# Rework of the layer-0 opening: input loads, row statistics, modulated hidden tiles and the first query products on a shared event schedule

A Trainium2 kernel in Tile, reviewed for correctness before it was run.

## The reference

~~~python
import jax, jax.numpy as jnp
from jax import lax
import numpy as np
D_MODEL = 1024
BATCH = 1
SEQ = 1024
DEPTH = 2
GRID_W = 64
CTX_LEN = 256
HEAD_DIM = 64
N_Q_HEADS = 16
N_KV_HEADS = 4
Q_PER_KV = N_Q_HEADS // N_KV_HEADS
D_ATTN = N_Q_HEADS * HEAD_DIM
D_KV = N_KV_HEADS * HEAD_DIM
D_LRU = D_MODEL
LRU_BLOCKS = 16
LRU_BLOCK = D_LRU // LRU_BLOCKS
CONV_W = 4
CONV_PAD_LEFT = 2
LRU_C = 8.0
ROPE_THETA = 10000.0
Q_BLOCK = 128
EPS = 1e-6
D_IN = 2 * D_ATTN + 2 * D_KV + 2 * D_LRU + 2 * D_MODEL
kernel_name = "hybrid_gqa_rglru_dit_trunk"
def rmsnorm(u, g):
    u32 = u.astype(jnp.float32)
    y = u32 * lax.rsqrt(jnp.mean(u32 * u32, axis=-1, keepdims=True) + EPS)
    return (y * g.astype(jnp.float32)).astype(u.dtype)
def modulation(cond, w_mod, b_mod):
    m = jax.nn.silu(cond) @ w_mod + b_mod
    shift, scale, gate = jnp.split(m, 3, axis=-1)
    if cond.ndim == 2:
        shift, scale, gate = shift[:, None, :], scale[:, None, :], gate[:, None, :]
    return shift, scale, gate
def split_proj(p):
    sizes = (D_ATTN, D_KV, D_KV, D_ATTN, D_LRU, D_LRU, 2 * D_MODEL)
    points = [sum(sizes[:i + 1]) for i in range(len(sizes) - 1)]
    return jnp.split(p, points, axis=-1)
def axial_rope(u, rows, cols):
    half = HEAD_DIM // 2
    quarter = half // 2
    freqs = ROPE_THETA ** (-jnp.arange(quarter, dtype=jnp.float32) / quarter)
    def rot(seg, pos):
        ang = pos.astype(jnp.float32)[:, None] * freqs
        cos = jnp.cos(ang)[None, :, None, :]
        sin = jnp.sin(ang)[None, :, None, :]
        s = seg.astype(jnp.float32)
        s1, s2 = s[..., :quarter], s[..., quarter:]
        return jnp.concatenate([s1 * cos - s2 * sin, s2 * cos + s1 * sin], axis=-1)
    out = jnp.concatenate([rot(u[..., :half], rows), rot(u[..., half:], cols)], axis=-1)
    return out.astype(u.dtype)
def gqa(q, k, v):
    s = jnp.einsum('bqkgd,bskd->bkgqs', q, k).astype(jnp.float32)
    p = jax.nn.softmax(s, axis=-1).astype(v.dtype)
    return jnp.einsum('bkgqs,bskd->bqkgd', p, v)
def latent_attention(q, k_all, v_all):
    B, n = q.shape[0], q.shape[1]
    nb = n // Q_BLOCK
    qb = q.reshape(B, nb, Q_BLOCK, N_KV_HEADS, Q_PER_KV, HEAD_DIM).swapaxes(0, 1)
    o = lax.map(lambda qblk: gqa(qblk, k_all, v_all), qb)
    return o.swapaxes(0, 1).reshape(B, n, D_ATTN)
def centred_conv(u, w, b):
    n = u.shape[1]
    up = jnp.pad(u, ((0, 0), (CONV_PAD_LEFT, CONV_W - 1 - CONV_PAD_LEFT), (0, 0)))
    out = up[:, 0:n] * w[0]
    for j in range(1, CONV_W):
        out = out + up[:, j:j + n] * w[j]
    return out + b
def block_diag(u, w):
    ub = u.reshape(u.shape[:-1] + (LRU_BLOCKS, LRU_BLOCK))
    return jnp.einsum('bnhi,hij->bnhj', ub, w).reshape(u.shape)
def lru_coeffs(u, w_gates, b_gates, lam):
    u32 = u.astype(jnp.float32)
    r = jax.nn.sigmoid(block_diag(u32, w_gates[0].astype(jnp.float32)) + b_gates[0].astype(jnp.float32))
    i = jax.nn.sigmoid(block_diag(u32, w_gates[1].astype(jnp.float32)) + b_gates[1].astype(jnp.float32))
    log_a = -LRU_C * r * jax.nn.softplus(-lam.astype(jnp.float32))
    a = jnp.exp(log_a)
    b = jnp.sqrt(-jnp.expm1(2.0 * log_a)) * (i * u32)
    return a, b
def _scan_combine(left, right):
    a1, b1 = left
    a2, b2 = right
    return a1 * a2, a2 * b1 + b2
def linear_scan(a, b, h0, reverse):
    if h0 is not None:
        idx = -1 if reverse else 0
        b = b.at[:, idx].add(a[:, idx] * h0)
    _, h = lax.associative_scan(_scan_combine, (a, b), reverse=reverse, axis=1)
    return h
def lru_branch(u_ctx, u_lat, conv_w, conv_b, w_gates, b_gates, lam, need_ctx):
    uc = centred_conv(u_ctx, conv_w, conv_b)
    ul = centred_conv(u_lat, conv_w, conv_b)
    h_ctx_dirs, h_lat_dirs = [], []
    for d, rev in enumerate((False, True)):
        a_c, b_c = lru_coeffs(uc, w_gates[d], b_gates[d], lam[d])
        h_c = linear_scan(a_c, b_c, None, rev)
        h_end = h_c[:, 0] if rev else h_c[:, -1]
        a_l, b_l = lru_coeffs(ul, w_gates[d], b_gates[d], lam[d])
        h_lat_dirs.append(linear_scan(a_l, b_l, h_end, rev))
        h_ctx_dirs.append(h_c)
    y_lat = (h_lat_dirs[0] + h_lat_dirs[1]).astype(u_lat.dtype)
    y_ctx = (h_ctx_dirs[0] + h_ctx_dirs[1]).astype(u_ctx.dtype) if need_ctx else None
    return y_ctx, y_lat
def merge_branches(o_attn, g_attn, o_lru, g_lru, g_merge, w_a_out, w_b_out, w_out):
    ya = (o_attn * jax.nn.silu(g_attn)) @ w_a_out
    yb = (o_lru * jax.nn.silu(g_lru)) @ w_b_out
    gma, gmb = jnp.split(g_merge, 2, axis=-1)
    return (jax.nn.sigmoid(gma) * ya + jax.nn.sigmoid(gmb) * yb) @ w_out
def setup_inputs(seed: int = 0) -> dict:
    key = jax.random.key(seed)
    ks = jax.random.split(key, 20)
    def nrm(k, shape, s):
        return jax.random.normal(k, shape, jnp.float32) * s
    a0 = jax.random.uniform(ks[14], (DEPTH, 2, D_LRU), jnp.float32, minval=0.9, maxval=0.999)
    return {
        "x": nrm(ks[0], (BATCH, SEQ, D_MODEL), 1.0),
        "c": nrm(ks[1], (BATCH, D_MODEL), 1.0),
        "ctx": nrm(ks[2], (BATCH, CTX_LEN, D_MODEL), 1.0),
        "c_ctx": nrm(ks[3], (D_MODEL,), 1.0),
        "norm_g": 1.0 + nrm(ks[4], (DEPTH, D_MODEL), 0.05),
        "w_mod": nrm(ks[5], (DEPTH, D_MODEL, 3 * D_MODEL), 0.5 * D_MODEL ** -0.5),
        "b_mod": nrm(ks[6], (DEPTH, 3 * D_MODEL), 0.01),
        "w_in": nrm(ks[7], (DEPTH, D_MODEL, D_IN), D_MODEL ** -0.5),
        "q_norm_g": 1.0 + nrm(ks[8], (DEPTH, HEAD_DIM), 0.05),
        "k_norm_g": 1.0 + nrm(ks[9], (DEPTH, HEAD_DIM), 0.05),
        "conv_w": nrm(ks[10], (DEPTH, CONV_W, D_LRU), CONV_W ** -0.5),
        "conv_b": nrm(ks[11], (DEPTH, D_LRU), 0.01),
        "lru_gate_w": nrm(ks[12], (DEPTH, 2, 2, LRU_BLOCKS, LRU_BLOCK, LRU_BLOCK), LRU_BLOCK ** -0.5),
        "lru_gate_b": nrm(ks[13], (DEPTH, 2, 2, D_LRU), 0.01),
        "lru_lambda": jnp.log(a0) - jnp.log1p(-a0),
        "w_a_out": nrm(ks[15], (DEPTH, D_ATTN, D_MODEL), D_ATTN ** -0.5),
        "w_b_out": nrm(ks[16], (DEPTH, D_LRU, D_MODEL), D_LRU ** -0.5),
        "w_out": nrm(ks[17], (DEPTH, D_MODEL, D_MODEL), D_MODEL ** -0.5),
    }
def reference(x, c, ctx, c_ctx, norm_g, w_mod, b_mod, w_in, q_norm_g, k_norm_g, conv_w, conv_b,
              lru_gate_w, lru_gate_b, lru_lambda, w_a_out, w_b_out, w_out):
    B, n, _ = x.shape
    L = ctx.shape[1]
    ROWS = n // GRID_W
    rows = jnp.broadcast_to(jnp.arange(ROWS)[:, None], (ROWS, GRID_W)).reshape(-1)
    cols = jnp.broadcast_to(jnp.arange(GRID_W)[None, :], (ROWS, GRID_W)).reshape(-1)
    scale = HEAD_DIM ** -0.5
    for l in range(DEPTH):
        need_ctx = l < DEPTH - 1
        sh_l, sc_l, gt_l = modulation(c, w_mod[l], b_mod[l])
        sh_c, sc_c, gt_c = modulation(c_ctx, w_mod[l], b_mod[l])
        h_lat = rmsnorm(x, norm_g[l]) * (1.0 + sc_l) + sh_l
        h_ctx = rmsnorm(ctx, norm_g[l]) * (1.0 + sc_c) + sh_c
        q_l, k_l, v_l, ga_l, u_l, gb_l, gm_l = split_proj(h_lat @ w_in[l])
        q_c, k_c, v_c, ga_c, u_c, gb_c, gm_c = split_proj(h_ctx @ w_in[l])
        q_l = axial_rope(rmsnorm(q_l.reshape(B, n, N_Q_HEADS, HEAD_DIM), q_norm_g[l]), rows, cols) * scale
        k_l = axial_rope(rmsnorm(k_l.reshape(B, n, N_KV_HEADS, HEAD_DIM), k_norm_g[l]), rows, cols)
        v_l = v_l.reshape(B, n, N_KV_HEADS, HEAD_DIM)
        k_c = rmsnorm(k_c.reshape(B, L, N_KV_HEADS, HEAD_DIM), k_norm_g[l])
        v_c = v_c.reshape(B, L, N_KV_HEADS, HEAD_DIM)
        k_all = jnp.concatenate([k_c, k_l], axis=1)
        v_all = jnp.concatenate([v_c, v_l], axis=1)
        o_lat = latent_attention(q_l, k_all, v_all)
        lru_c, lru_l = lru_branch(u_c, u_l, conv_w[l], conv_b[l], lru_gate_w[l], lru_gate_b[l],
                                  lru_lambda[l], need_ctx)
        x = x + gt_l * merge_branches(o_lat, ga_l, lru_l, gb_l, gm_l, w_a_out[l], w_b_out[l], w_out[l])
        if need_ctx:
            q_c = rmsnorm(q_c.reshape(B, L, N_Q_HEADS, HEAD_DIM), q_norm_g[l]) * scale
            o_ctx = gqa(q_c.reshape(B, L, N_KV_HEADS, Q_PER_KV, HEAD_DIM), k_c, v_c).reshape(B, L, D_ATTN)
            ctx = ctx + gt_c * merge_branches(o_ctx, ga_c, lru_c, gb_c, gm_c, w_a_out[l], w_b_out[l], w_out[l])
    return x
_drawn_inputs = setup_inputs
def setup_inputs(seed=0):
    import zlib
    import numpy as np
    out = dict(_drawn_inputs(seed))
    spreads = {}
    factors = {'ctx': 6.576,
     'c_ctx': 3.161,
     'norm_g': 3.872,
     'b_mod': 5.01,
     'q_norm_g': 8.0,
     'k_norm_g': 8.0,
     'conv_b': 8.0,
     'lru_gate_b': 8.0}
    for name, (base, spread) in spreads.items():
        noise = np.random.default_rng([zlib.crc32(name.encode()), seed]).standard_normal(out[name].shape)
        drawn = base * np.exp(spread * noise) if base else spread * noise
        out[name] = __import__('jax').numpy.asarray(drawn.astype(out[name].dtype))
    for name, factor in factors.items():
        out[name] = (out[name] * factor).astype(out[name].dtype)
    return out
~~~

## The kernel before

This version passed the check below.

Parts that the change does not touch are left out, as marked.

~~~python
import heapq
import itertools
from contextlib import ExitStack
import numpy as np
import concourse.bass as bass
import concourse.tile as tile
from concourse import mybir
from concourse._compat import with_exitstack
import concourse._compat as _compat
def _warn_once_fixed(msg, *args, **kwargs):
    pass
_compat.warn_once_per_call_stack = _warn_once_fixed
_compat.log.warn_once_per_call_stack = _warn_once_fixed
try:
    import concourse.bass as _b
    _b.log.warn_once_per_call_stack = _warn_once_fixed
except Exception:
    pass
F32 = mybir.dt.float32
F32R = mybir.dt.float32r
AF = mybir.ActivationFunctionType
OP = mybir.AluOpType
AX = mybir.AxisListType
PSUM = bass.MemoryType.PSUM
DRAM = bass.MemoryType.DRAM
D = 1024
SEQ = 1024
CTX = 256
TOK = SEQ + CTX
DEPTH = 2
KT = 8
EPS = 1e-6
Q0, K0, V0, GA0, U0, GB0, GMA0, GMB0 = 0, 8, 10, 12, 20, 28, 36, 44
CH = {"L0": (256, 512), "L1": (768, 512), "C": (0, 256)}
PC = {}
# ... lines 36 to 40 left out
PW = _n
def r32(ap):
    return ap.bitcast(F32)
class Timeline:
    def __init__(self):
        self.now, self.n, self.heap, self.due, self.late = 0.0, 0, [], None, set()
    def at(self, delay, fn, late=False):
        self.n += 1
        base = self.now if self.due is None else self.due
        heapq.heappush(self.heap, (base + delay, self.n, fn))
        if late:
            self.late.add(self.n)
    def step(self):
        self.due, _, fn = heapq.heappop(self.heap)
        fn()
        self.due = None
    def pump(self):
        while self.heap and self.heap[0][0] <= self.now:
            self.step()
    def fill(self, gen):
        for _ in gen:
            self.pump()
    def drain(self, keep_late=False):
        kept = []
        while self.heap:
# ... lines 66 to 72 left out
def trunk_kernel(ctx: ExitStack, tc: tile.TileContext, xT, cc, par, wmod, win, wgate, wo,
                 rope_c, rope_s, out):
    nc = tc.nc
    V, S, G, DMA = nc.vector, nc.scalar, nc.gpsimd, nc.sync
    ctx.enter_context(tc.manual_schedule(engines={mybir.EngineType.PE}))
    tl = Timeline()
    const = ctx.enter_context(tc.tile_pool(name="const", bufs=1))
    wpool = ctx.enter_context(tc.tile_pool(name="wts", bufs=2))
    hpool = ctx.enter_context(tc.tile_pool(name="hid", bufs=1))
    ring = ctx.enter_context(tc.tile_pool(name="ring", bufs=1))
    psum = ctx.enter_context(tc.tile_pool(name="psum", bufs=1, space=PSUM))
    dram = ctx.enter_context(tc.tile_pool(name="scratch", bufs=1, space=DRAM))
    def ptile(tag, name):
        tag = "s" if tag == "g" else tag
        bufs = {"s": 6, "av": 2}[tag]
        return psum.tile([128, 512], F32, name=name, tag=tag, bufs=bufs)
    banks = {"order": ["g"], "i": 0}
    def use_banks(*tags):
        banks["order"], banks["i"] = tags, 0
    def gbank(name):
        banks["i"] += 1
        return ptile(banks["order"][banks["i"] % len(banks["order"])], name)
    def mix(name):
        return ring.tile([128, 1286], F32, name=name, tag="mix", bufs=4)
    def sm(name, dt=F32):
        return ring.tile([128, 512], dt, name=name, tag="sm", bufs=3)
    def mm(o, a, b, start, stop, cost=None):
        n = 1
        for d in b.shape[1:]:
# ... lines 102 to 112 left out
    par_sb = const.tile([128, DEPTH, PW], F32, name="par")
    gate_c, lam_c = PC["gate_b"][0], PC["lam"][0]
    DMA.dma_start(par_sb[:, :, 0:gate_c + 16], par[:, :, 0:gate_c + 16])
    cc_sb = const.tile([128, KT, 2], F32, name="cc")
    DMA.dma_start(cc_sb, cc)
    ones = const.tile([128, 1], F32, name="ones")
    V.memset(ones, 1.0)
    sel32 = const.tile([128, 32], F32, name="sel32")
# ... lines 121 to 123 left out
    ones32 = const.tile([128, 32], F32, name="ones32")
    V.memset(ones32, 1.0)
    ident = const.tile([128, 128], F32, name="ident")
# ... lines 127 to 129 left out
    sel4 = const.tile([128, 2], F32, name="sel4")
# ... lines 131 to 138 left out
    csp = const.tile([128, KT, 32], F32, name="csp")
    V.memset(csp, 0.0)
    V.tensor_scalar(csp[:, :, 0:2], cs, 0.5, None, op0=OP.mult)
    for l in range(DEPTH):
        gq8[l] = const.tile([128, 1], F32, name=f"gq8{l}")
# ... lines 144 to 150 left out
    def recurrent_consts(l):
        lam = p(l, "lam", 0, 16)
        t = sm("spt")[:, 0:96].rearrange("p (a b) -> p a b", a=6)
        V.tensor_scalar(t[:, 1], lam, -1.0, None, op0=OP.mult)
        V.tensor_max(t[:, 0], lam, t[:, 1])
        S.activation(t[:, 1], t[:, 0], AF.Exp, scale=-1.0)
        V.tensor_scalar(t[:, 2], t[:, 1], 2.0, None, op0=OP.add)
        V.reciprocal(t[:, 3], t[:, 2])
# ... lines 159 to 164 left out
        V.scalar_tensor_tensor(t[:, 4], t[:, 4], 2.0, t[:, 2], op0=OP.mult, op1=OP.mult)
        V.tensor_scalar(t[:, 5], lam, -1.0, 0.0, op0=OP.mult, op1=OP.max)
        V.tensor_add(t[:, 4], t[:, 4], t[:, 5])
        sp = const.tile([128, 2, 16], F32, name=f"sp{l}")
# ... lines 169 to 171 left out
        hb = const.tile([128, 32], F32, name=f"hgb{l}")
        V.tensor_scalar(hb, p(l, "gate_b", 0, 32), 0.5, None, op0=OP.mult)
        hgb[l] = hb
    def split(dst_hi, dst_lo, src, hi_eng="v", lo_eng="v"):
# ... lines 176 to 179 left out
        else:
            S.activation(dst_hi, src, AF.Copy)
        (V if lo_eng == "v" else G).tensor_sub(dst_lo, src, r32(dst_hi))
    def gm_order(l):
        rest = [o + t for t in range(8) for o in (GMB0, GMA0)]
        order, last = rest[:1], rest.pop()
        rest = rest[1:]
        for i in range(22):
            t = max(0, int((i - 1) / 2.44 + 0.49))
            if round(2.44 * t + 1) == i and t < 8:
                order.append(GA0 + t)
            else:
                order.append(rest.pop(0))
        assert not rest and len(order) == 23
        return order + [last]
    seq = []
    for l in range(DEPTH):
        seq += [win[l, Q0 + t] for t in range(8)] + [win[l, K0 + t] for t in range(2)]
        for t in range(8):
            seq += [win[l, U0 + t], win[l, GB0 + t]]
        seq += [win[l, o] for o in gm_order(l)]
        for half in range(2):
            for i in (1, 0, 2):
                seq += [wo[l, i, j] for j in range(8)]
    raws, ready, pos = {}, {}, [0]
    weng = ["a"]
    def w_load(i):
        if i < len(seq) and i not in raws:
            raws[i] = []
            for h in range(2):
                raw = wpool.tile([128, 4, 128], F32, name="wraw", tag="wraw", bufs=3)
                DMA.dma_start(raw.rearrange("p k n -> p (k n)"), seq[i][:, 512 * h:512 * h + 512])
                raws[i].append(raw)
    def w_split(i):
        if i < len(seq) and i not in ready:
            w_load(i)
            hi = wpool.tile([128, KT, 128], F32R, name="whi", tag="whi")
            lo = wpool.tile([128, KT, 128], F32R, name="wlo", tag="wlo")
            for h, raw in enumerate(raws[i]):
                split(hi[:, 4 * h:4 * h + 4], lo[:, 4 * h:4 * h + 4], raw, weng[0], "v")
            ready[i] = hi, lo
    def w_next():
        i = pos[0]
        pos[0] += 1
        w_split(i)
        return i, ready[i]
    def w_ahead(i):
        w_split(i + 1)
        tl.at(3.5, lambda: w_load(i + 2))
    def gemm(ps, w, h, n):
        hi, lo = w
        xh, xl = h
        for k in range(KT):
            mm(ps[:, :n], hi[:, k], xh[:, k, :n], k == 0, False)
            mm(ps[:, :n], hi[:, k], xl[:, k, :n], False, False)
            mm(ps[:, :n], lo[:, k], xh[:, k, :n], False, k == KT - 1)
            yield
    def gemm_tile(h, chs, evac):
        i, w = w_next()
        w_ahead(i)
        for c in chs:
            ps = gbank("gps")
            yield from gemm(ps, w, h[c], CH[c][1])
            evac(c, ps)
    mods = {}
    def mod_start(l):
        mods[l] = [const.tile([128, 24, 2], F32, name=f"m{l}"), None, None]
    def mod_done(l, i, n, ps):
        m = mods[l][0]
        V.tensor_add(m[:, i:i + n], ps[:, 0:2 * n].rearrange("p (j s) -> p j s", s=2),
                     p(l, "b_mod", i, n)[:, :, None].to_broadcast([128, n, 2]))
        if 8 <= i < 16:
            if mods[l][1] is None:
                mods[l][1] = const.tile([128, 8, 2], F32, name=f"ma{l}")
            V.scalar_tensor_tensor(mods[l][1][:, i - 8:i - 8 + n], m[:, i:i + n], 1.0,
                                   p(l, "norm_g", i - 8, n)[:, :, None].to_broadcast([128, n, 2]),
                                   op0=OP.add, op1=OP.mult)
        if i + n == 24:
            gt = mods[l][2] = const.tile([128, 8, 2], F32, name=f"mg{l}")
            V.tensor_scalar(gt, m[:, 16:24], 0.5, None, op0=OP.mult)
    def mod_half(ps, half, wm, n):
        for k in range(4):
            mm(ps[32 * k:32 * k + 32, :n], csp[:, 4 * half + k], wm[:, k], half == 0, half == 1, 0.215 * n / 512)
    def modulation(l, b, half, wm, box):
        if half == 0:
            box["ps"] = ptile("s", "modps")
        mod_half(box["ps"], half, wm, 512)
        tl.pump()
        if half == 1:
            mod_turn(l, 4 * b, 4, box["ps"], 1.0)
    def mod_turn(l, i, n, ps, wait):
        row = sm("mrow")
        S.activation(row[:, 0:n * 128], ps[:, 0:n * 128], AF.Copy)
        def turn():
            pt = ptile("s", "modpt")
            for j in range(n):
                mm(pt[:, 2 * j:2 * j + 2], row[:, j * 128:(j + 1) * 128], sel4, True, True, 0.2)
            mod_done(l, i, n, pt)
        tl.at(wait, turn)
    def modulation_side(l, blocks):
        for hb in [2 * b + i for b in blocks for i in range(2)]:
            wms = []
            for half in range(2):
                wm = mix("wm")[:, 0:1024].rearrange("p (k n) -> p k n", k=4)
                DMA.dma_start(wm, wmod[l, half * 512:half * 512 + 512, hb * 256:(hb + 1) * 256]
                              .rearrange("(k p) n -> p k n", p=128))
                wms.append(wm)
                for _ in range(3):
                    yield
            for _ in range(4):
                yield
            ps = ptile("av", "modps")
            for half in range(2):
                mod_half(ps, half, wms[half], 256)
            mod_turn(l, 2 * hb, 2, ps, 3.0)
            for _ in range(4):
                yield
    HS = {"L0": ("h0", "h1"), "L1": ("h2", "h3"), "C": ("c0", "c1")}
    H = {}
    def htile(tag, n):
        return hpool.tile([128, KT, n], F32R, name=tag, tag=tag, bufs=1)
    sqa = {}
    def sq_add(work, c, j, x):
        n = CH[c][1]
        if j == 0:
            sqa[c] = hpool.tile([128, 512], F32, name="sqa", tag=HS[c][0], bufs=1)
            S.activation(sqa[c][:, :n], x, AF.Square)
        else:
            sq = sm("sq")
            S.activation(sq[:, :n], x, AF.Square)
            V.tensor_add(sqa[c][:, :n], sqa[c][:, :n], sq[:, :n])
    def rsqrt_small(ss, scale, t):
        V.tensor_scalar(t[:, 1], ss, scale, EPS, op0=OP.mult, op1=OP.add)
        S.activation(t[:, 2], t[:, 1], AF.Sqrt)
        V.reciprocal(t[:, 3], t[:, 2])
# ... lines 315 to 317 left out
    def norm_chunk(l, c, xs, gap):
        off, n = CH[c]
        nt = n // 128
        st = 1 if c == "C" else 0
        box = {}
        def sums():
            box["ss"] = ptile("av", "ssn")
            for j in range(nt):
                mm(box["ss"][:, j:j + 1], sqa[c][:, j * 128:(j + 1) * 128], ones, True, True)
            t = const.tile([128, 4, 4], F32, name="rst", tag="rst", bufs=2)
            rsqrt_small(box["ss"][:, :nt], 1.0 / D, t[:, :, :nt])
            box["r"] = t
            tl.at(2.5, bcast)
        def bcast():
            box["rb"] = ptile("av", "rb")
            for j in range(nt):
                mm(box["rb"][:, j * 128:(j + 1) * 128],
                   box["r"][:, 0, j:j + 1].to_broadcast([128, 128]), ident, True, True)
            H[c] = htile(HS[c][0], n), htile(HS[c][1], n)
            for k in range(KT):
                tl.at(0.5 + k * gap, lambda k=k: make(k))
        def make(k):
            a, m = mods[l][1], mods[l][0]
            hi, lo = H[c]
            xn = sm("xn")
            V.scalar_tensor_tensor(xn[:, :n], xs[:, k, :n], a[:, k, st:st + 1], box["rb"][:, :n],
                                   op0=OP.mult, op1=OP.mult)
            S.activation(hi[:, k], xn[:, :n], AF.Identity, bias=m[:, k, st:st + 1])
            V.scalar_tensor_tensor(lo[:, k], xn[:, :n], m[:, k, st:st + 1], r32(hi[:, k]),
                                   op0=OP.add, op1=OP.subtract)
        return sums
    def dtile(l, name, shape):
        return dram.tile(shape, F32, name=f"{name}_{l}")
    def och_of(l):
        return ("L0", "L1") if l == DEPTH - 1 else ("L0", "C", "L1")
    ALL = ("L0", "C", "L1")
    class Group:
        def __init__(self, l, tiles, g, chs, store, name):
            self.l, self.tiles, self.g, self.chs, self.store = l, tiles, g, chs, store
            self.qg, self.work = {}, None
            self.parts, self.sq = [chs], {}
            self.o0 = 0 if "C" in chs else CTX
            self.n = TOK - self.o0
            self.rows = [dtile(l, f"{name}{t}", [2, 2, self.n]) for t in tiles]
        def evac(self, i, c, ps):
            off, n = CH[c]
            if i not in self.qg:
                self.qg[i] = mix("qg")
            S.activation(self.qg[i][:, off:off + n], ps[:, :n], AF.Copy, scale=self.g)
            part = next(p_ for p_ in self.parts if c in p_)
            o = min(CH[x][0] for x in part)
            if (i, o) not in self.sq:
                self.sq[i, o] = self.work().tile([128, TOK], F32, name="sqq", tag="sqq") if self.work else mix("sqq")
            S.activation(self.sq[i, o][:, off - o:off - o + n], ps[:, :n], AF.Square)
            if c == part[-1]:
                tl.at(7.0, lambda: self.sums(i, part, o))
        def sums(self, i, part, o):
            sq, w = self.sq.pop((i, o)), sum(CH[c][1] for c in part) // 4
            ss = ptile("av", "ssq")
            for x in range(4):
                mm(ss[32 * x:32 * x + 32, :w], sel32, sq[:, x * w:x * w + w], True, True, 0.05 + 0.43 * w / 1024)
            row = sm("qrow")
            S.activation(row[:, :w], ss[:, :w], AF.Copy)
            def put():
                for e in range(2):
                    dst = self.rows[i][0, e, o - self.o0:o - self.o0 + 4 * w]
                    DMA.dma_start(dst.rearrange("(x w) -> x w", x=4), row[e:128:32, :w])
            tl.at(1.2, put)
            if part is self.parts[-1]:
                tl.at(4.0, lambda: self.norm(i))
        def norm(self, i):
            nx = self.n // 64
            flat = [self.rows[i][x].rearrange("e n -> (e n)").rearrange("(p x) -> p x", p=128) for x in range(2)]
            ss = const.tile([128, 20], F32, name="ssc", tag="ssc", bufs=2)[:, :nx]
            DMA.dma_start(ss, flat[0])
            def root():
                t = const.tile([128, 4, 20], F32, name="rst", tag="rstq", bufs=2)[:, :, :nx]
                rsqrt_small(ss, 1.0 / 64, t)
                tl.at(2.6, lambda: DMA.dma_start(flat[1], t[:, 0]))
                d = 5.0
                for c in self.chs:
                    tl.at(d, lambda c=c: self.spread(i, c))
                    d += 1.6 if c == "C" else 3.2
            tl.at(2.5, root)
        def spread(self, i, c):
            off, n = CH[c]
            o = off - self.o0
            rb = self.work().tile([128, 512], F32, name="rb", tag="rb", bufs=3)
            for e in range(2):
                DMA.dma_start(rb[64 * e:64 * e + 64, :n],
                              self.rows[i][1, e:e + 1, o:o + n].to_broadcast([64, n]))
            tl.at(3.0, lambda: self.apply(i, c, rb))
        def apply(self, i, c, rb):
            work = self.work()
            off, n = CH[c]
            a = self.qg[i][:, off:off + n]
            if c != "C":
                o = off - CTX
                rc, rs = work.rope
                sh = work.tile([128, 512], F32, name="sh", tag="sh")
                V.stream_shuffle(sh, a, [(i_ + 16) % 32 for i_ in range(32)])
                t1 = work.tile([128, 512], F32, name="t1", tag="t1")
# ... lines 420 to 423 left out
            f = work.tile([128, 512], F32, name="qf", tag="qf")
            V.tensor_mul(f[:, :n], rb[:, :n], a[:, :n])
            hl = work.tile([128, 2, 512], F32R, name="qhl", tag="qhl")
            split(hl[:, 0, :n], hl[:, 1, :n], f[:, :n])
            self.store(self.tiles[i], c, hl)
        def products(self, i, chs, w):
            for c in chs:
                ps = gbank("qps")
                yield from gemm(ps, w, H[c], CH[c][1])
                self.evac(i, c, ps)
    LD = {}
    def layer_dram(l):
# ... lines 436 to 441 left out
        d["za"] = {(t, c): dtile(l, f"za{t}{c}", [128, CH[c][1]]) for t in range(8) for c in och}
        d["ls"] = {(t, c): dtile(l, f"ls{t}{c}", [4, 512] if c == "C" else [2, 4, 512]) for t in range(8) for c in och}
        d["l"] = {(t, c): dtile(l, f"l{t}{c}", [2, CH[c][1]]) for t in range(8) for c in och}
        d["gm"] = {(t, c): dtile(l, f"gm{t}{c}", [128, CH[c][1]]) for t in range(16) for c in och}
    def make_groups(l):
        d = LD[l]
        def store_k(t, c, hl):
            off, n = CH[c]
            DMA.dma_start(d["k"][t][:, :, off:off + n].rearrange("s p n -> p s n"), r32(hl[:, :, :n]))
        def store_q(t, c, hl):
            n = CH[c][1]
            DMA.dma_start(d["q"][t, c].rearrange("s p n -> p s n"), r32(hl[:, :, :n]))
        gs = [Group(l, (2 * i, 2 * i + 1), gq8[l], och_of(l), store_q, "rq") for i in range(4)]
        gs.append(Group(l, (0, 1), p(l, "kg"), ALL, store_k, "rk"))
        return gs
    def first_products(g):
        g.parts = [[c for c in g.chs if c != "L1"], ["L1"]]
        i0, w0 = w_next()
        w_split(i0 + 1)
        tl.at(3.5, lambda: w_load(i0 + 2))
        yield from g.products(0, [c for c in g.chs if c != "L1"], w0)
        i1, w1 = w_next()
        yield from g.products(1, [c for c in g.chs if c != "L1"], w1)
        yield "half"
        yield from g.products(0, ["L1"], w0)
        w_ahead(i1)
        yield from g.products(1, ["L1"], w1)
    for l in range(DEPTH):
        layer_dram(l)
    groups = make_groups(0)
    first = first_products(groups[0])
    def weave(a, b, rate):
        for i, x in enumerate(a):
            if i > 24 and int(i * rate) != int((i - 1) * rate):
                next(b, None)
            yield x
        yield from b
    def take_half(gen):
        for x in gen:
            if x == "half":
                return
            yield
    use_banks("g", "s")
    with tc.tile_pool(name="prep", bufs=1, reuse_waits="tile") as work:
        xs, arrive, scaled = {}, {}, set()
        mod_start(0)
        blocks = (0, 2, 1, 3)
        def load_x(c, k):
            off, n = CH[c]
            if c not in xs:
                xs[c] = work.tile([128, KT, n], F32, name="xs" + c)
            DMA.dma_start(xs[c][:, k:k + 4], xT[:, k:k + 4, off:off + n])
        def load_wm(i):
            wm = work.tile([128, 4, 512], F32, name="wm", tag="wm", bufs=4)
            r0, c0 = (i % 2) * 512, blocks[i // 2] * 512
            DMA.dma_start(wm, wmod[0, r0:r0 + 512, c0:c0 + 512].rearrange("(k p) n -> p k n", p=128))
            xs[i] = wm
        def scale_rows(c):
            n = CH[c][1]
            nt = n // 128
            box = {}
            def sums():
                for j in range(KT):
                    sq_add(work, c, j, xs[c][:, j])
                tl.at(5.0 if c != "C" else 3.5, sums2)
            def sums2():
                ss = ptile("av", "ssn")
                for j in range(nt):
                    mm(ss[:, j:j + 1], sqa[c][:, j * 128:(j + 1) * 128], ones, True, True)
                t = box["t"] = const.tile([128, 4, 4], F32, name="rst", tag="rst", bufs=2)
                rsqrt_small(ss[:, :nt], 1.0 / D, t[:, :, :nt])
                tl.at(2.5, bcast)
            def bcast():
                rb = ptile("av", "rb")
                for j in range(nt):
                    mm(rb[:, j * 128:(j + 1) * 128],
                       box["t"][:, 0, j:j + 1].to_broadcast([128, 128]), ident, True, True)
                for k in range(KT):
                    scaled.add(c)
                    if c == "L1":
                        tl.at(0.5 + 1.4 * k, lambda k=k: late(k, rb))
                    else:
                        V.tensor_mul(xs[c][:, k], xs[c][:, k], rb[:, :n])
            def late(k, rb):
                V.tensor_mul(xs[c][:, k], xs[c][:, k], rb[:, :n])
                modulate(c, k, 1)
            return sums
        def modulate(c, k0, nk=4):
            assert c in scaled
            n = CH[c][1]
            if k0 == 0:
                H[c] = htile(HS[c][0], n), htile(HS[c][1], n)
            hi, lo = H[c]
            st = 1 if c == "C" else 0
            a, m = mods[0][1], mods[0][0]
            for k in range(k0, k0 + nk):
                S.activation(hi[:, k], xs[c][:, k], AF.Identity, scale=a[:, k, st:st + 1], bias=m[:, k, st:st + 1])
                xn = mix("xn")[:, :n]
                V.tensor_scalar(xn, xs[c][:, k], a[:, k, st:st + 1], m[:, k, st:st + 1], op0=OP.mult, op1=OP.add)
                V.tensor_sub(lo[:, k], xn, r32(hi[:, k]))
        clock, tl.now = 2.5, 2.5
        for what in (0, 1, 2, "L0", 3, 4, 5, "C", 6, 7, "w", "L1"):
            if isinstance(what, int):
                clock += 3.3
                load_wm(what)
                arrive[what] = clock
            elif what == "w":
                w_split(0)
                clock += 1.9
            else:
                for k in (0, 4):
                    load_x(what, k)
                clock += 3.3 if what == "C" else 6.6
                arrive[what] = clock
                tl.n += 1
                heapq.heappush(tl.heap, (clock, tl.n, scale_rows(what)))
        box = {}
        for i in range(8):
            tl.now = max(tl.now, arrive[i])
            modulation(0, blocks[i // 2], i % 2, xs[i], box)
            if i == 5:
                tl.at(0.0, lambda: modulate("L0", 0))
        tl.at(1.0, lambda: modulate("C", 0))
        tl.at(1.2, lambda: modulate("L0", 4))
        tl.at(4.0, lambda: modulate("C", 4))
        tl.now += 2.0
        tl.fill(take_half(first))
        tl.drain()
    x_src = {c: (lambda j, c=c: xT[:, j, CH[c][0]:CH[c][0] + CH[c][1]]) for c in CH}
    for l in range(DEPTH):
        last = l == DEPTH - 1
        och = och_of(l)
        dd = LD[l]
        with tc.tile_pool(name="qk", bufs=2, reuse_waits="tile") as work:
            class Work:
                tile = staticmethod(work.tile)
            rc = work.tile([128, SEQ], F32, name="rc", bufs=1)
            DMA.dma_start(rc, rope_c)
            rs = work.tile([128, SEQ], F32, name="rs", bufs=1)
            DMA.dma_start(rs, rope_s)
            Work.rope = rc, rs
            for g in groups:
                g.work = lambda: Work
            wvh = work.tile([128, KT, 256], F32R, name="wvh", bufs=1)
            wvl = work.tile([128, KT, 256], F32R, name="wvl", bufs=1)
            def load_wv(i, k):
                wvr = sm("wvr")
                DMA.dma_start(wvr, win[l, V0 + i][:, 512 * k:512 * k + 512])
                cs_ = slice(i * 128, (i + 1) * 128)
                def f():
                    split(wvh[:, 4 * k:4 * k + 4, cs_], wvl[:, 4 * k:4 * k + 4, cs_],
                          wvr.rearrange("p (k n) -> p k n", k=4), "g", "v")
                tl.at(3.0, f)
            for i in range(2):
                for k in range(2):
                    tl.at(30.0 + 10.0 * (2 * i + k), lambda i=i, k=k: load_wv(i, k))
            if l == 0:
                tl.at(10.0, recurrent_params)
            tl.at(20.0, lambda: recurrent_consts(l))
            tl.fill(first)
            for g in groups[1:]:
                for i in range(2):
                    wi, w = w_next()
                    w_ahead(wi)
                    tl.fill(g.products(i, g.chs, w))
            def values():
                for tt in (2, 3, 4, 5, 0, 1, 6, 7, 8, 9):
                    c = "C" if tt < 2 else ("L0" if tt < 6 else "L1")
                    o = tt * 128 - CH[c][0]
                    xh, xl = H[c]
                    ps = gbank("vps")
                    for k in range(KT):
                        sh, sl = xh[:, k, o:o + 128], xl[:, k, o:o + 128]
                        mm(ps[:, :256], sh, wvh[:, k], k == 0, False)
                        mm(ps[:, :256], sh, wvl[:, k], False, False)
                        mm(ps[:, :256], sl, wvh[:, k], False, k == KT - 1)
                        if k % 2:
                            yield
                    st = work.tile([128, 4, 2, 64], F32R, name="vst", tag="vst")
                    pv = ps[:, :256].rearrange("p (h d) -> p h d", d=64)
                    S.activation(st[:, :, 0], pv, AF.Copy)
                    V.tensor_sub(st[:, :, 1], pv, r32(st[:, :, 0]))
                    DMA.dma_start(dd["v"][:, :, tt].rearrange("h p (s d) -> p h s d", s=2), r32(st))
            tl.fill(values())
            tl.drain()
        use_banks("g", "av")
        with tc.tile_pool(name="lru", bufs=1, reuse_waits="tile") as work:
            sp = sp4[l]
            class Lru:
                def __init__(self, t):
                    self.t, self.left = t, len(ALL)
                    self.gw = work.tile([128, 4, 64], F32, name="gw", bufs=2)
                    for h in (slice(0, 64), slice(64, 128)):
                        DMA.dma_start(self.gw[h], wgate[l, t][h, :, h])
                    self.up = mix("up")
                    G.memset(self.up[:, 0:2], 0.0)
                    G.memset(self.up[:, 258:261], 0.0)
                    G.memset(self.up[:, 1285:1286], 0.0)
                    self.g2 = None
                def wt(self, name, bufs=1, dt=F32):
                    return work.tile([128, TOK], dt, name=name, tag=name, bufs=bufs)
# ... lines 643 to 649 left out
                def conv(self):
                    t, up = self.t, self.up
                    cw = [p(l, "conv_w", j * 8 + t) for j in range(4)]
                    c0 = work.tile([128, 1283], F32, name="c0", tag="c0")
                    S.activation(c0, up[:, 0:1283], AF.Identity, scale=cw[0], bias=p(l, "conv_b", t))
                    V.scalar_tensor_tensor(c0, up[:, 1:1284], cw[1], c0, op0=OP.mult, op1=OP.add)
                    V.scalar_tensor_tensor(c0, up[:, 2:1285], cw[2], c0, op0=OP.mult, op1=OP.add)
# ... lines 657 to 662 left out
                    self.tg = [[self.wt(f"tr{d}"), self.wt(f"ti{d}", 2)] for d in range(2)]
                    self.todo = ["C", "L0", "L1"]
                    tl.at(20.0 if last else 24.0, self.gate)
                def exchange(self, a, b):
# ... lines 667 to 669 left out
                def gate(self):
                    c = self.todo.pop(0)
                    off, n = CH[c]
                    ps = [ptile("s", "gtps") for _ in range(4)]
                    for gi in range(2):
                        for h in range(2):
                            rows = slice(64 * h, 64 * h + 64)
                            for d in range(2):
                                o = 64 * (h ^ d)
                                mm(ps[2 * gi + d][o:o + 64, :n], self.gw[rows, 2 * d + gi], self.uc[rows, off:off + n],
                                   True, True, 0.03 + 0.245 * n / 512)
                    for gi in range(2):
                        for d in range(2):
                            dg = 2 * d + gi
                            S.activation(self.tg[d][gi][:, off:off + n], ps[2 * gi + d][:, :n], AF.Tanh, scale=0.5,
                                         bias=hgb[l][:, dg * 8 + self.t:dg * 8 + self.t + 1])
                    if self.todo:
# ... lines 687 to 689 left out
                def coeffs(self):
# ... lines 691 to 700 left out
                    def gated(d):
                        i = co[d][2]
                        V.scalar_tensor_tensor(i, i, 1.0, self.us if d else self.uc, op0=OP.add, op1=OP.mult)
                    def square(d):
                        b = co[d][1]
                        V.scalar_tensor_tensor(b, b, 1.0, self.tg[d][0], op0=OP.add, op1=OP.mult)
# ... lines 707 to 769 left out
        with tc.tile_pool(name="att", bufs=2, reuse_waits="tile") as work:
            kv = {}
            def load_kv(g):
                k1 = work.tile([128, TOK], F32R, name="k1", tag="k1")
                k2 = work.tile([128, TOK], F32R, name="k2", tag="k2")
# ... lines 775 to 779 left out
                v = work.tile([128, 10, 128], F32R, name="vv", tag="vv")
# ... lines 781 to 783 left out
            cnt = [0]
            def add(g, fn):
                cnt[0] += 1
                ev.append((g, cnt[0], fn))
            zt = {}
            class Unit:
# ... lines 790 to 807 left out
                def load(self):
                    qa = self.qa = work.tile([128, 512], F32R, name="qa", tag="qa", bufs=3)
                    qb = self.qb = work.tile([128, 512], F32R, name="qb", tag="qb", bufs=3)
# ... lines 811 to 817 left out
                    self.mp = work.tile([128, 4, 4], F32, name="mp", tag="mp", bufs=3)
# ... lines 819 to 824 left out
                def smax(self):
                    nb = 1 if self.e == 2 else 3
                    mz = work.tile([128, 4], F32, name="mz", tag="mz", bufs=3)
                    mr = work.tile([128, 4], F32R, name="mr", tag="mr", bufs=3)
# ... lines 829 to 836 left out
                def s2(self, kt):
# ... lines 838 to 842 left out
                    pf = work.tile([128, 512], F32, name="pf", tag="pf", bufs=3)
                    ph = work.tile([128, 512], F32R, name="ph", tag="ph", bufs=4)
                    pl = work.tile([128, 512], F32R, name="pl", tag="pl", bufs=4)
# ... lines 846 to 862 left out
                def acc_tile(self, x):
                    self.accs[x] = work.tile([128, 512], F32, name="acc", tag="acc", bufs=5)
                    return self.accs[x]
                def av(self, kt):
                    v = kv[self.t // 2][2]
                    if kt == 0:
# ... lines 869 to 871 left out
                    mm(self.o, v[:, kt], pl, False, kt == self.nkt - 1)
                def evac(self):
                    off, n = CH[self.c]
                    if self.t not in zt:
# ... lines 876 to 894 left out
                def recip(self):
# ... lines 896 to 898 left out
                    rq = const.tile([128, 40], F32, name="rq", tag="rq", bufs=2)
# ... lines 900 to 950 left out
        with tc.tile_pool(name="outp", bufs=1, reuse_waits="tile") as work:
            def load_z(src, c, hi, lo, pace=0.0):
                n = CH[c][1]
                def load(k):
# ... lines 955 to 963 left out
            def wtile(tag, n, dt=F32R):
                return work.tile([128, KT, n], dt, name=tag, tag=tag)
# ... lines 966 to 969 left out
            def halves(h, nxt):
                half = [c for c in (("L0", "C"), ("L1",))[h] if c in och]
                A = h == 0
# ... lines 973 to 983 left out
                m = {c: wtile({"C": "mC", "L0": "mL", "L1": "f"}[c], n[c], F32) for c in half}
                def parts(name):
                    t = mix(name)
                    return {c: t[:, 512 * i:512 * i + n[c]] for i, c in enumerate(half)}
# ... lines 988 to 992 left out
                for j in range(KT):
                    tg = gate_tiles(8 + j)
                    def evac(c, ps):
                        V.scalar_tensor_tensor(m[c][:, j], tg[c], 1.0, ps[:, :n[c]], op0=OP.add, op1=OP.mult)
                    yield from gemm_tile(zb, half, evac)
                za["C"] = za_load("C") if "C" in half else None
                mg = {}
                for c in half:
# ... lines 1001 to 1004 left out
                    else:
                        mc = work.tile([128, 2, KT, 256], F32R, name="mgC", tag="f")
                        mg[c] = mc[:, 0], mc[:, 1]
                def merge(j):
                    tg = gate_tiles(j)
                    def evac(c, ps):
                        V.scalar_tensor_tensor(tg[c], tg[c], 1.0, ps[:, :n[c]], op0=OP.add, op1=OP.mult)
                        V.tensor_add(tg[c], tg[c], m[c][:, j])
                        split(mg[c][0][:, j], mg[c][1][:, j], tg[c], "a", "v")
                    return evac
                def product(j, c, w, evac):
                    ps = gbank("gps")
                    yield from gemm(ps, w, za[c], n[c])
# ... lines 1018 to 1037 left out
                for j in range(KT):
                    xr = parts("xr")
                    for c in half:
                        DMA.dma_start(xr[c], x_src[c](j))
                    def evac(c, ps):
                        off = CH[c][0]
                        st = 1 if c == "C" else 0
# ... lines 1045 to 1118 left out
_NAMES = ["xT", "cc", "par", "wmod", "win", "wgate", "wo", "ropec", "ropes"]
def kernel(**inputs):
# ... lines 1121 to 1124 left out
    for name, a in zip(_NAMES, _layout(inputs)):
        a = np.ascontiguousarray(a)
        arrays[f"in_{name}_dram"] = a
        args.append(nc.dram_tensor(f"in_{name}_dram", a.shape, mybir.dt.from_np(a.dtype),
                                   kind="ExternalInput").ap())
    args.append(nc.dram_tensor("out_0_dram", (128, KT, SEQ), F32, kind="ExternalOutput").ap())
# ... lines 1131 to 1136 left out
~~~

## The change

The opening phase is rebuilt so that the tensor engine starts the first query products earlier. Row sums of squares are accumulated by small matmuls into PSUM instead of by VectorE adds. The normalised and modulated hidden tiles are made in one pass, as `norm_chunk` already does. All loads, modulation blocks, weight splits and statistics are placed on the timeline by estimated arrival, and the L0 products for the first two query tiles run in two K halves around the late modulation blocks.

~~~diff
--- before.py
+++ after.py
@@ -263,9 +263,8 @@
     def modulation(l, b, half, wm, box):
         if half == 0:
             box["ps"] = ptile("s", "modps")
         mod_half(box["ps"], half, wm, 512)
-        tl.pump()
         if half == 1:
             mod_turn(l, 4 * b, 4, box["ps"], 1.0)
     def mod_turn(l, i, n, ps, wait):
         row = sm("mrow")
@@ -468,105 +467,121 @@
         yield from g.products(1, ["L1"], w1)
     for l in range(DEPTH):
         layer_dram(l)
     groups = make_groups(0)
-    first = first_products(groups[0])
+    def opening_products(g):
+        g.parts = [[c for c in g.chs if c != "L1"], ["L1"]]
+        (_, w0), (i1, w1) = w_next(), w_next()
+        ps = [gbank("qps") for _ in range(2)]
+        for k0 in (0, 4):
+            for i, (hi, lo) in enumerate((w0, w1)):
+                xh, xl = H["L0"]
+                for k in range(k0, k0 + 4):
+                    mm(ps[i], hi[:, k], xh[:, k], k == 0, False)
+                    mm(ps[i], hi[:, k], xl[:, k], False, False)
+                    mm(ps[i], lo[:, k], xh[:, k], False, k == KT - 1)
+                    yield
+                if k0:
+                    g.evac(i, "L0", ps[i])
+            yield "more"
+        yield from g.products(0, ["C"], w0)
+        yield from g.products(1, ["C"], w1)
+        yield "more"
+        yield from g.products(0, ["L1"], w0)
+        w_ahead(i1)
+        yield from g.products(1, ["L1"], w1)
+    first = opening_products(groups[0])
     def weave(a, b, rate):
         for i, x in enumerate(a):
             if i > 24 and int(i * rate) != int((i - 1) * rate):
                 next(b, None)
             yield x
         yield from b
     def take_half(gen):
         for x in gen:
-            if x == "half":
+            if x in ("half", "more"):
                 return
             yield
     use_banks("g", "s")
     with tc.tile_pool(name="prep", bufs=1, reuse_waits="tile") as work:
-        xs, arrive, scaled = {}, {}, set()
+        xs, box = {}, {}
         mod_start(0)
         blocks = (0, 2, 1, 3)
-        def load_x(c, k):
+        def load_x(c):
             off, n = CH[c]
-            if c not in xs:
-                xs[c] = work.tile([128, KT, n], F32, name="xs" + c)
-            DMA.dma_start(xs[c][:, k:k + 4], xT[:, k:k + 4, off:off + n])
+            xs[c] = work.tile([128, KT, n], F32, name="xs" + c)
+            for k in (0, 4):
+                DMA.dma_start(xs[c][:, k:k + 4], xT[:, k:k + 4, off:off + n])
         def load_wm(i):
             wm = work.tile([128, 4, 512], F32, name="wm", tag="wm", bufs=4)
             r0, c0 = (i % 2) * 512, blocks[i // 2] * 512
             DMA.dma_start(wm, wmod[0, r0:r0 + 512, c0:c0 + 512].rearrange("(k p) n -> p k n", p=128))
             xs[i] = wm
-        def scale_rows(c):
+        def stats(c, made):
             n = CH[c][1]
             nt = n // 128
-            box = {}
-            def sums():
-                for j in range(KT):
-                    sq_add(work, c, j, xs[c][:, j])
-                tl.at(5.0 if c != "C" else 3.5, sums2)
-            def sums2():
-                ss = ptile("av", "ssn")
+            b = {}
+            def square(k):
+                sq = sm("sq")
+                S.activation(sq[:, :n], xs[c][:, k], AF.Square)
+                tl.at(1.2, lambda: add(k, sq))
+            def add(k, sq):
+                if k == 0:
+                    b["ss"] = ptile("av", "ssn")
                 for j in range(nt):
-                    mm(ss[:, j:j + 1], sqa[c][:, j * 128:(j + 1) * 128], ones, True, True)
-                t = box["t"] = const.tile([128, 4, 4], F32, name="rst", tag="rst", bufs=2)
-                rsqrt_small(ss[:, :nt], 1.0 / D, t[:, :, :nt])
-                tl.at(2.5, bcast)
+                    mm(b["ss"][:, j:j + 1], sq[:, j * 128:(j + 1) * 128], ones, k + j == 0, k == KT - 1 and j == nt - 1, 0.11)
+                if k == KT - 1:
+                    t = b["t"] = const.tile([128, 4, 4], F32, name="rst", tag="rst", bufs=2)
+                    rsqrt_small(b["ss"][:, :nt], 1.0 / D, t[:, :, :nt])
+                    tl.at(3.0, bcast)
             def bcast():
-                rb = ptile("av", "rb")
+                rb = b["rb"] = ptile("av", "rb")
                 for j in range(nt):
-                    mm(rb[:, j * 128:(j + 1) * 128],
-                       box["t"][:, 0, j:j + 1].to_broadcast([128, 128]), ident, True, True)
+                    mm(rb[:, j * 128:(j + 1) * 128], b["t"][:, 0, j:j + 1].to_broadcast([128, 128]), ident, True, True)
+                H[c] = htile(HS[c][0], n), htile(HS[c][1], n)
                 for k in range(KT):
-                    scaled.add(c)
-                    if c == "L1":
-                        tl.at(0.5 + 1.4 * k, lambda k=k: late(k, rb))
-                    else:
-                        V.tensor_mul(xs[c][:, k], xs[c][:, k], rb[:, :n])
-            def late(k, rb):
-                V.tensor_mul(xs[c][:, k], xs[c][:, k], rb[:, :n])
-                modulate(c, k, 1)
-            return sums
-        def modulate(c, k0, nk=4):
-            assert c in scaled
-            n = CH[c][1]
-            if k0 == 0:
-                H[c] = htile(HS[c][0], n), htile(HS[c][1], n)
-            hi, lo = H[c]
-            st = 1 if c == "C" else 0
-            a, m = mods[0][1], mods[0][0]
-            for k in range(k0, k0 + nk):
-                S.activation(hi[:, k], xs[c][:, k], AF.Identity, scale=a[:, k, st:st + 1], bias=m[:, k, st:st + 1])
-                xn = mix("xn")[:, :n]
-                V.tensor_scalar(xn, xs[c][:, k], a[:, k, st:st + 1], m[:, k, st:st + 1], op0=OP.mult, op1=OP.add)
-                V.tensor_sub(lo[:, k], xn, r32(hi[:, k]))
-        clock, tl.now = 2.5, 2.5
-        for what in (0, 1, 2, "L0", 3, 4, 5, "C", 6, 7, "w", "L1"):
+                    due(max(made(k), tl.due + 0.5 + 0.2 * k), lambda k=k: make(k))
+            def make(k):
+                a, m = mods[0][1], mods[0][0]
+                st = 1 if c == "C" else 0
+                hi, lo = H[c]
+                xn = sm("xn")
+                V.scalar_tensor_tensor(xn[:, :n], xs[c][:, k], a[:, k, st:st + 1], b["rb"][:, :n],
+                                       op0=OP.mult, op1=OP.mult)
+                S.activation(hi[:, k], xn[:, :n], AF.Identity, bias=m[:, k, st:st + 1])
+                V.scalar_tensor_tensor(lo[:, k], xn[:, :n], m[:, k, st:st + 1], r32(hi[:, k]),
+                                       op0=OP.add, op1=OP.subtract)
+            for k in range(KT):
+                tl.at((0.65 if n == 512 else 0.4) * k, lambda k=k: square(k))
+        def due(at, fn):
+            tl.n += 1
+            heapq.heappush(tl.heap, (at, tl.n, fn))
+        def mod(i):
+            modulation(0, blocks[i // 2], i % 2, xs[i], box)
+        made = {"L0": lambda k: 21.0 + 0.6 * k if k < 4 else 30.8 + 0.7 * k, "C": lambda k: 0.0, "L1": lambda k: 0.0}
+        clock = 2.5
+        for what in ("L0", 0, 1, 2, 3, "w", 4, 5, 6, 7, "C", "L1"):
             if isinstance(what, int):
-                clock += 3.3
                 load_wm(what)
-                arrive[what] = clock
+                clock += 2.7
+                due(clock, lambda i=what: mod(i))
             elif what == "w":
-                w_split(0)
-                clock += 1.9
+                w_load(0)
+                raws[1] = [mix("wraw")[:, 0:512].rearrange("p (k n) -> p k n", k=4) for _ in range(2)]
+                for h, raw in enumerate(raws[1]):
+                    DMA.dma_start(raw.rearrange("p k n -> p (k n)"), seq[1][:, 512 * h:512 * h + 512])
+                clock += 2.8
+                due(clock, lambda: (w_split(0), w_split(1)))
             else:
-                for k in (0, 4):
-                    load_x(what, k)
-                clock += 3.3 if what == "C" else 6.6
-                arrive[what] = clock
-                tl.n += 1
-                heapq.heappush(tl.heap, (clock, tl.n, scale_rows(what)))
-        box = {}
-        for i in range(8):
-            tl.now = max(tl.now, arrive[i])
-            modulation(0, blocks[i // 2], i % 2, xs[i], box)
-            if i == 5:
-                tl.at(0.0, lambda: modulate("L0", 0))
-        tl.at(1.0, lambda: modulate("C", 0))
-        tl.at(1.2, lambda: modulate("L0", 4))
-        tl.at(4.0, lambda: modulate("C", 4))
-        tl.now += 2.0
-        tl.fill(take_half(first))
+                load_x(what)
+                clock += 2.7 if what == "C" else 5.4
+                due(clock, lambda c=what: stats(c, made[c]))
+        for at in (23.5, 36.8, 46.0):
+            while tl.heap and tl.heap[0][0] <= at:
+                tl.now = max(tl.now, tl.heap[0][0])
+                tl.step()
+            tl.now = max(tl.now, at)
+            tl.fill(take_half(first))
         tl.drain()
     x_src = {c: (lambda j, c=c: xT[:, j, CH[c][0]:CH[c][0] + CH[c][1]]) for c in CH}
     for l in range(DEPTH):
         last = l == DEPTH - 1
~~~

## The check

The check is the build for the chip, then a run in the instruction-level simulator with its race detector on. The run must end, and the outputs must be finite and agree with the reference within bounds. The ways it can end:

A. it passes
B. a data race: two accesses to the same memory (SBUF, PSUM or DRAM) that nothing orders, a PSUM bank conflict among them
C. a semaphore race: a wait that different increments can meet, or an increment or clear that is not ordered with a wait and can change what the wait sees
D. deadlock or hang: instructions wait on each other for ever, whether the build finds the cycle, the simulator stops, or the run times out
E. NaN or inf turns up in an output or on the way
F. wrong values: finite, but they differ from the reference by more than the check allows
G. a read of memory that was never written or still holds another tile's data, or an access out of bounds
H. the build refuses the kernel: no space, an operand or instruction that the hardware rules do not allow, or a check of the builder such as low-precision accumulation
I. the chip stops the program with an error

## The review, before the run

**Accumulation in `stats` (least trusted place).** `mm(b["ss"][:, j:j + 1], ..., k + j == 0, k == KT - 1 and j == nt - 1, 0.11)` interleaves up to four column groups in one bank and sets start once. The output covers 128 partitions, so that start clears the written bits of the whole bank in all four quadrants. The Trainium skill, "PSUM — Partial Sum Buffer", allows exactly this: start on the first matmul only, with later groups on disjoint columns. At k=0, columns 1 to 3 find clear bits and overwrite; from k=1 on every column adds. Stale bits and NaN from before the start do not enter. The bank belongs to this tile alone, and `rsqrt_small` reads it after the last matmul. What remains open is a stricter simulator rule about the stop flag, which only the last column receives.

**Event order, layer 0.**
- L0 statistics start at 7.9. The last `square` is at 12.45, the last `add` at 13.65 and `bcast` at 16.65, which sets `H["L0"]`.
- Modulation runs at 10.6, 13.3, 16.0 and 18.7, with turns at 14.3 and 19.7. `make(0..3)` at 21.0 to 22.8 therefore has shift and scale for k 0–3.
- Blocks 1 and 3 turn at 27.9 and 33.3. `make(4..7)` runs at 33.6 to 35.7.
- The products at 23.5 read k 0–3 and those at 36.8 read k 4–7, so every `hi`/`lo` slice is written first.
- C: `bcast` at 42.0, last `make` at 43.9, products at 46.0.
- L1 `make` ends near 51 and is finished by `tl.drain()` before its products run in the next pool.

Delays inside a step count from `due`, so matmul cost does not shift these chains. Removing `tl.pump()` from `modulation` avoids a nested step that would reset `due`.

**PSUM slots.** Tag "av" has 2: rb L0 lives 16.65–35.7, ss C first writes at 36.2, ss L1 lives 41.6–46.15, rb C 42.0–43.9, rb L1 from 49.15. Never more than two are live. Tag "s" has 6: the two open `qps` tiles plus short-lived `modps`/`modpt` fit.

**Ring `sm`, 3 slots.** The L0 and L1 squares keep at most two live, plus one `xn` or `mrow`. C is tight: `square(3)` and `add(0)` both fall at about 36.2. The square may be traced first, giving a fourth live tile. ScalarE then waits for PE's `add(0)`, which needs sq0, a free "av" slot and what is traced before it on PE, and none of that needs the fourth square, so no cycle forms.

**Ring `mix`, 4 slots.** The two `wraw` halves are freed by `w_split(1)` at 21.5. Then qg0, sqq0, qg1 and sqq1 take all four. `xn` moved to `sm`, so nothing else asks for one until the sums free sqq.

**Weights.** `whi`/`wlo` have two slots, held by tiles 0 and 1. `w_ahead(i1)` splits tile 2 only after `products(0, ["L1"], w0)`, the last reader of w0. `raws[1]` is present, so `w_split(1)` does not load again. Its shape [128,4,128] matches the split.

**`wm`, 4 buffers.** Load 4 is emitted before the reader of load 0. The earlier version did the same; PE's `mod(0)` reads only `wm` 0 and constants, and nothing traced before it on PE needs load 4.

**Generator.** There are three "more" yields and three fills; the remainder is taken by `tl.fill(first)`. `parts` is unchanged, so each `sqq` gets L0 and C before `sums` reads 768 columns.

**Numerics and operands.** `make` repeats the formulas of `norm_chunk`, with one PSUM input per VectorE instruction. The order of the fp32 sum changes negligibly. K coverage is 0–7, with start at k=0 and stop at k=7.

**Closures.** `k`, `c` and `i` are bound by default arguments or as parameters; the inner `add` and `made` shadow safely.

Chances: A 86, B 1, C 1, D 4, E 1, F 3, G 2, H 2, I 0.

Forecast: A

## The result

The version passed the check. It also gave the right result on a Trainium2 chip.

## An earlier try

An earlier version of this change read memory that it had not written, or went out of bounds:

~~~text
RuntimeError: Attempt to read data for sbuf tensor h0_520 (id: 44) accessed memory that's uninitialized
~~~

From that version to this one:

~~~diff
--- before.py
+++ after.py
@@ -551,19 +551,19 @@
                 V.scalar_tensor_tensor(lo[:, k], xn[:, :n], m[:, k, st:st + 1], r32(hi[:, k]),
                                        op0=OP.add, op1=OP.subtract)
             for k in range(KT):
                 tl.at((0.65 if n == 512 else 0.4) * k, lambda k=k: square(k))
         def due(at, fn):
             tl.n += 1
             heapq.heappush(tl.heap, (at, tl.n, fn))
         def mod(i):
             modulation(0, blocks[i // 2], i % 2, xs[i], box)
-        made = {"L0": lambda k: (21.5 if k < 4 else 30.5) + 1.4 * k, "C": lambda k: 0.0, "L1": lambda k: 0.0}
+        made = {"L0": lambda k: 21.0 + 0.6 * k if k < 4 else 30.8 + 0.7 * k, "C": lambda k: 0.0, "L1": lambda k: 0.0}
         clock = 2.5
         for what in ("L0", 0, 1, 2, 3, "w", 4, 5, 6, 7, "C", "L1"):
             if isinstance(what, int):
                 load_wm(what)
                 clock += 2.7
                 due(clock, lambda i=what: mod(i))
             elif what == "w":
                 w_load(0)
                 raws[1] = [mix("wraw")[:, 0:512].rearrange("p (k n) -> p k n", k=4) for _ in range(2)]
~~~

## Which parts matter

Each of these was run through the same check:

- the change without its part at lines 267 to 267 (from `tl.pump()`) of the kernel before: passed the check

## Why

**The clock decides trace order, and trace order decides correctness.** The timeline runs while the kernel is being built, so a read emitted before its write has no producer to wait for. The earlier try shows this, and one line separates it from the passing version.

- **Earlier try.** `make(k)` for L0 was due at `(21.5 if k < 4 else 30.5) + 1.4 * k`, that is 21.5, 22.9, 24.3, 25.7, then 36.1, 37.5, 38.9, 40.3. The product passes begin at 23.5 and 36.8. By these due times only k 0–1 of the first half and k 4 of the second come before entry. The rest relied on `self.pump()` between yields keeping ahead of the products. The tool reported an uninitialised read of `h0_520`, and `h0` is the `hi` tile of L0.
- **Passing version.** `21.0 + 0.6 * k if k < 4 else 30.8 + 0.7 * k` gives 21.0 to 22.8 and 33.6 to 35.7. Each half is fully emitted before its pass starts, whatever a matmul costs on the clock.

**The lower bound is tight too.** `make` reads the shift and scale that `mod_done` writes. Blocks 0 and 2 turn at 14.3 and 19.7, before 21.0. Blocks 1 and 3 turn at 27.9 and 33.3, and `make(4)` is due at 33.6, a margin of 0.3. An L0 entry for k 4–7 due before 33.3 would read scale columns not yet written (not run).

**The other chunks.** C has its `bcast` at 42.0 and its last `make` at 43.9, before the pass at 46.0. The L1 `make` calls end near 51.05. They are emitted at the latest by `tl.drain()`, before `tl.fill(first)` runs the L1 products.

**`tl.pump()` in `modulation`.** The version that kept it passed, so removing it is not what makes the kernel correct. A nested `step` sets `self.due = None`, after which a later `tl.at` counts from `tl.now`. That can move a turn only if some other event is due by the time the modulation matmuls have been emitted. After 32.3, the block with the 0.3 margin, the next events are at 33.6 and 34.3. Four matmuls at the stated cost 0.215 reach 33.16, if `mm` adds its cost to `tl.now` and the pass at 23.5 has not already carried `tl.now` beyond 32.3.

**Sums of squares in PSUM.** `k + j == 0` raises start once for the bank. At k=0 the later columns find clear bits and overwrite; from k=1 all columns add. With start at `k == 0` for every j, each start would clear its neighbours' bits, and on a chip every column but the last would on k=1 overwrite its first term (not run). The Trainium skill, "PSUM — Partial Sum Buffer", states the rule that allows the single start.

**Slots.**
- The two "av" buffers never hold more than two live tiles: `rb` of L0 is last read by `make(7)` at 35.7, `ss` of C is first written near 36.2, and `ss` of L1 (41.6–46.15) overlaps only `rb` of C (42.0–43.9).
- The second-tile weights borrow two of the four `mix` slots, and `w_split(1)` reads them at 21.5. `qg` and `sqq` need slots only from the pass at 36.8.
- `w_ahead(i1)` comes after `products(0, ["L1"], w0)`, so the third weight tile takes over a slot whose readers are already emitted.

**Not settled.** The message does not say which slice of `h0` was read first. The default `mm` cost and the line that advances `tl.now` are left out above, so it cannot be counted exactly. The slot and accumulation arguments rest on the code and the passing runs; no ablation tests them.

## On a chip

A simulator pass leaves open whether the silicon's written bits behave as the single start in `add` assumes and whether the estimated times save any real time, since no timing is shown. The first rests on the skill page on PSUM, which describes the bits as cleared per bank and quadrant. The stated result closes the value question for this version, as it was also right on a Trainium2 chip.

## The review in hindsight

The forecast was right. The deciding step was the event table: "`make(0..3)` at 21.0 to 22.8" against "The products at 23.5", and "`make(4..7)` runs at 33.6 to 35.7" against 36.8. That comparison is the one the earlier try failed, with 25.7 and 40.3 in place of 22.8 and 35.7. The review also checked the other side, the turns at 19.7 and 33.3, so both ends of each window were closed with numbers.

Two points were weaker. The accumulation in `stats` was named as the least trusted place, while the earlier try shows that the hand-set times carried the risk. The review gave those times without remarking on the 0.3 between the turn at 33.3 and `make(4)` at 33.6.

It also said that removing `tl.pump()` "avoids a nested step that would reset `due`". That is true of the code, but no time was worked out for it, and the run that kept the call passed.

## What to carry to other kernels

Where a build-time clock decides the order in which code is emitted, list for each slice of a tile the due time of every write and the start of the first pass that reads that slice, and require the last write to come first. Check the other end too: each write must come after the events that produce its own inputs. When several column groups are open at once in a PSUM bank, count the starts: one start on the first matmul issued there, if it covers the quadrants of the rest, keeps the other columns' sums, and a start per group clears the bits of its neighbours in the same quadrants.
